# A change to a kernel

A Trainium2 kernel in Tile. Each change is traced through the code before it is run; then its result is given, and at the end why.

## The inputs

From the reference program:

~~~python
D_MODEL = 2048
BATCH = 1
SEQ = 256
DEPTH = 1
HEAD_DIM = 128
MLA_HEADS = D_MODEL // (2 * HEAD_DIM)
MOBA_HEADS = D_MODEL // (2 * HEAD_DIM)
MLA_NOPE = 128
MLA_ROPE = 64
MLA_V = 128
KV_RANK = 512
MOBA_BLOCK = 256
MOBA_TOPK = 3
Q_CHUNK = 128
MOBA_Q_CHUNK = 64
PLE_DIM = 256
ROPE_THETA = 10000.0
EPS = 1e-6
NEG = -1e30
D_FF = -(-8 * D_MODEL // (3 * 256)) * 256
MLA_Q_COLS = MLA_HEADS * (MLA_NOPE + MLA_ROPE)
MOBA_W = MOBA_HEADS * HEAD_DIM
MLA_OUT = MLA_HEADS * MLA_V
MIX_WIDTH = MLA_OUT + MOBA_W
IN_COLS = MLA_Q_COLS + KV_RANK + MLA_ROPE + 3 * MOBA_W
kernel_name = "hybrid_mla_moba_parallel_heads"
_drawn_inputs = setup_inputs
def setup_inputs(seed: int = 0) -> dict:
    key = jax.random.key(seed)
    ks = jax.random.split(key, 20)
    f32 = jnp.float32
    def w(k, shape, fan_in):
        return jax.random.normal(k, shape, f32) * (fan_in ** -0.5)
    def gain(k, shape):
        return 1.0 + 0.02 * jax.random.normal(k, shape, f32)
    x = jax.random.normal(ks[0], (BATCH, SEQ, D_MODEL), f32)
    p = jax.random.normal(ks[1], (DEPTH, BATCH, SEQ, PLE_DIM), f32)
    positions = jnp.broadcast_to(jnp.arange(SEQ, dtype=jnp.int32)[None, :], (BATCH, SEQ))
    return {
        "x": x,
        "p": p,
        "positions": positions,
        "attn_norm": gain(ks[2], (DEPTH, D_MODEL)),
        "w_in": w(ks[3], (DEPTH, D_MODEL, IN_COLS), D_MODEL),
        "kv_norm": gain(ks[4], (DEPTH, KV_RANK)),
        "w_ukv": w(ks[5], (DEPTH, KV_RANK, MLA_HEADS * (MLA_NOPE + MLA_V)), KV_RANK),
        "w_o": w(ks[6], (DEPTH, MIX_WIDTH, D_MODEL), MIX_WIDTH),
        "ffn_norm": gain(ks[7], (DEPTH, D_MODEL)),
        "w_gate": w(ks[8], (DEPTH, D_MODEL, D_FF), D_MODEL),
        "w_up": w(ks[9], (DEPTH, D_MODEL, D_FF), D_MODEL),
        "w_down": w(ks[10], (DEPTH, D_FF, D_MODEL), D_FF),
        "ple_norm": gain(ks[11], (DEPTH, D_MODEL)),
        "w_ple_gate": w(ks[12], (DEPTH, D_MODEL, D_MODEL), D_MODEL),
        "w_ple_proj": w(ks[13], (DEPTH, PLE_DIM, D_MODEL), PLE_DIM),
        "final_norm": gain(ks[14], (D_MODEL,)),
    }
def setup_inputs(seed=0):
    import zlib
    import numpy as np
    out = dict(_drawn_inputs(seed))
    spreads = {}
    factors = {'attn_norm': 8.0, 'kv_norm': 8.0, 'ffn_norm': 4.21, 'ple_norm': 8.0, 'final_norm': 2.786}
    for name, (base, spread) in spreads.items():
        noise = np.random.default_rng([zlib.crc32(name.encode()), seed]).standard_normal(out[name].shape)
        drawn = base * np.exp(spread * noise) if base else spread * noise
        out[name] = __import__('jax').numpy.asarray(drawn.astype(out[name].dtype))
    for name, factor in factors.items():
        out[name] = (out[name] * factor).astype(out[name].dtype)
    return out
~~~

## The kernel

This version passes the check below. Parts that the changes do not touch are left out, as marked.

~~~python
from contextlib import ExitStack
from functools import partial
import concourse.bass as bass
import concourse.tile as tile
from concourse import mybir
from concourse._compat import with_exitstack
F32 = mybir.dt.float32
F32R = mybir.dt.float32r
BF = mybir.dt.bfloat16
I32 = mybir.dt.int32
AF = mybir.ActivationFunctionType
ALU = mybir.AluOpType
AX = mybir.AxisListType
PSUM = bass.MemoryType.PSUM
SEQ, D = 256, 2048
NT = SEQ // 128
KD = D // 128
HM, HB = 8, 8
NOPE, ROPE, DH = 128, 64, 128
RANK, PLE, DFF = 512, 256, 5632
C_KV = HM * (NOPE + ROPE)
C_PE = C_KV + RANK
C_QB = C_PE + ROPE
C_KB = C_QB + HB * DH
C_VB = C_KB + HB * DH
EPS = 1e-6
NEG = -1e30
MAGIC = 12582912.0
TWO_PI = 6.283185307179586
@with_exitstack
def kernel_body(ctx, tc, x, p, positions, attn_norm, w_in, kv_norm, w_ukv, w_o, ffn_norm,
# ... lines 32 to 35 left out
    const = ctx.enter_context(tc.tile_pool(name="const", bufs=1))
    wpool = ctx.enter_context(tc.tile_pool(name="wpool", bufs=3))
    big = ctx.enter_context(tc.tile_pool(name="big", bufs=1))
    work = ctx.enter_context(tc.tile_pool(name="work", bufs=2))
    small = ctx.enter_context(tc.tile_pool(name="small", bufs=2))
    dram = ctx.enter_context(tc.tile_pool(name="dram", bufs=1, space=bass.MemoryType.DRAM))
    psum = ctx.enter_context(tc.tile_pool(name="psum", bufs=1, space=PSUM))
    bank = [psum.tile([128, 512], F32, name=f"bank{i}") for i in range(8)]
    B = {"acc": bank[0:4], "rot": bank[4:8], "next": 0}
    def obank():
        b = B["rot"][B["next"] % len(B["rot"])]
        B["next"] += 1
        return b
    def swap_banks():
        n, rot = B["next"] % len(B["rot"]), B["rot"]
        B["acc"], B["rot"], B["next"] = rot[n:] + rot[:n], B["acc"], 0
    aT = [big.tile([128, KD, SEQ], F32R, name=f"aT{i}") for i in range(2)]
    xt = big.tile([128, NT, D], F32, name="x", tag="xh")
    x_v = x.rearrange("b (t q) d -> q (b t) d", q=128)
    def load_x(dst, c0, c1):
        nc.sync.dma_start(dst[:, :, c0:c1], x_v[:, :, c0:c1])
    jp = big.tile([128, 128], I32, name="jp", tag="vb")
    nc.gpsimd.iota(jp, pattern=[[1, 128]], base=0, channel_multiplier=-1)
    tabs = big.tile([128, 768], F32, name="tabs", tag="tabs")
    cos, sin = (tabs[:, i:i + 128].rearrange("q (t f) -> q t f", t=NT) for i in (0, 128))
    kpeT, inv, growa, growb = tabs[:, 256:512], tabs[:, 512:576], tabs[0:16, 640:768], tabs[0:36, 640:768]
    mask = big.tile([128, 384], F32, name="mask", tag="mask")
    nc.sync.dma_start(growa, attn_norm.rearrange("o (k q) -> (o k) q", q=128))
    load_x(xt, 0, 256)
    posi = const.tile([128, NT], I32, name="posi")
    def load_small():
        nc.gpsimd.tensor_copy(inv[:, 0:1], xt[:, 0, 256:257])
        nc.gpsimd.dma_start(inv, bass.AP(tensor=inv_freq.tensor, offset=inv_freq.offset, ap=[[0, 128], [1, 64]]))
        nc.gpsimd.dma_start(posi, positions.rearrange("o (t q) -> q (o t)", q=128))
        for g, r0, n in ((kv_norm, 0, 4), (ffn_norm, 4, 16), (ple_norm, 20, 16)):
            nc.gpsimd.dma_start(growb[r0:r0 + n], g.rearrange("o (k q) -> (o k) q", q=128))
    warm = const.tile([128, 1], F32, name="warm0")
    nc.vector.memset(warm, 0.0)
    nc.scalar.copy(warm, warm)
    ident = const.tile([128, 128], F32, name="ident")
# ... lines 76 to 79 left out
    gain = const.tile([128, 52], F32, name="gain")
    def gains(rows, c0):
        n = rows.shape[0]
        b = obank()
        nc.tensor.transpose(b[:, 0:n], rows, ident[:n, :n])
        nc.vector.tensor_copy(gain[:, c0:c0 + n], b[:, 0:n])
    zero = work.tile([128, 512], BF, name="junk", tag="junk")
    nc.vector.memset(zero, 0.0)
    def warm_up(n):
        wb = obank()
        for _ in range(n):
            nc.tensor.matmul(wb, zero[:, 0:128], zero, start=True, stop=True)
    warm_up(4)
    gains(growa, 0)
    G_ATT, G_KV, G_FFN, G_PLE = 0, 16, 20, 36
    def split_psum(hi, lo, ps, scale=None):
        if scale is None:
            nc.scalar.copy(hi, ps)
            nc.vector.tensor_tensor(lo, ps, hi.bitcast(F32), op=ALU.subtract)
        else:
            nc.scalar.mul(hi, ps, scale)
            nc.vector.scalar_tensor_tensor(lo, ps, scale, hi.bitcast(F32), op0=ALU.mult, op1=ALU.subtract)
    def act_transpose(src, k0, g0, dst, kd0=None, scaled=False, sums=None):
        kd0 = k0 if kd0 is None else kd0
        part = src[:, :, k0 * 128:k0 * 128 + 256]
        if scaled:
            part = S["nrm"][:, (k0 // 2) % 2]
        b = obank()
        for i in range(2):
            for t in range(NT):
                nc.tensor.transpose(b[:, (2 * i + t) * 128:(2 * i + t + 1) * 128],
                                    part[:, t, i * 128:(i + 1) * 128], ident)
        if sums is None:
            both = [(dst[0][:, kd0 + i, :], dst[1][:, kd0 + i, :], b[:, i * 256:(i + 1) * 256],
                     gain[:, g0 + k0 + i:g0 + k0 + i + 1]) for i in range(2)]
            for hi, _, ps, g in both:
                nc.scalar.mul(hi, ps, g)
            for hi, lo, ps, g in both:
                nc.vector.scalar_tensor_tensor(lo, ps, g, hi.bitcast(F32), op0=ALU.mult, op1=ALU.subtract)
            return
        whole, some = S["nrm"][:, 2], S["nrm"][:, 3]
        for i in range(2):
            nc.scalar.mul(whole[:, i], b[:, i * 256:(i + 1) * 256], gain[:, g0 + k0 + i:g0 + k0 + i + 1])
        split_psum(dst[0][:, kd0:kd0 + 2, :], dst[1][:, kd0:kd0 + 2, :], whole)
        a11, a21, a12, a22 = (whole[:, i, t * 128:(t + 1) * 128] for i in range(2) for t in range(2))
        some = some.rearrange("q a (b c) -> q (a b) c", b=2)[:, 0:3]
# ... lines 126 to 128 left out
        tt(some[:, 2], a21, a11, op=ALU.subtract)
        tt(sums[2], a12, some[:, 1], op=ALU.subtract)
        split_psum(sums[0], sums[1], some)
    def square_sum(src, acc):
        junk = work.tile([128, 512], BF, name="junk", tag="junk")
        nc.scalar.activation(junk[:, :src.shape[-1]], src, AF.Square, accum_out=acc)
    def make_rstd(ss, n, name):
        nt = ss.shape[1]
        v = small.tile([128, nt], F32, name="rs_v", tag="rs_v")
        nc.vector.tensor_reduce(v, ss, axis=AX.X, op=ALU.add)
        nc.vector.tensor_scalar(v, v, 1.0 / n, EPS, op0=ALU.mult, op1=ALU.add)
        s = small.tile([128, nt], F32, name="rs_s", tag="rs_s")
        nc.scalar.activation(s, v, AF.Sqrt)
        y = small.tile([128, nt], F32, name="rs_y", tag="rs_y")
        nc.vector.reciprocal(y, s)
        e = small.tile([128, nt], F32, name="rs_e", tag="rs_e")
# ... lines 145 to 147 left out
        r = const.tile([128, nt], F32, name=name)
# ... lines 149 to 151 left out
    class Unit:
        pass
    def group(name, srcs, ks, chunks, lhs, evac, pool=None, singles=0, per=2, sums=None, sevens=(), adding=(),
              order=None, swap=False, bank0=0, deep=False, into=None):
        pairs = [ks[i:i + 1] for i in range(singles)] + [ks[i:i + per] for i in range(singles, len(ks), per)]
        st = {"banks": None, "begun": set()}
        for i, pr in enumerate(pairs):
            u = Unit()
            u.name, u.srcs, u.ks, u.chunks, u.lhs, u.st = name, srcs, pr, chunks, lhs, st
            u.first, u.last, u.evac, u.pool = i == 0, i == len(pairs) - 1, evac, pool
            u.order = order or [(c, t) for c in range(len(chunks)) for t in range(NT)]
            u.idx, u.store, u.again, u.into = i, None, None, into
            u.strassen, u.sevens_first, u.sevens_end = i in sevens, i in sevens[:1], i in sevens[-1:]
            u.mixed, u.sums, u.swap, u.bank0, u.deep, u.adding = len(sevens) > 0, sums, swap, bank0, deep, i in adding
            units.append(u)
    raw = {}
    RING = 12
    raws = [wpool.tile([128, 2048], F32, name=f"raw{i}", tag=f"raw{i}", bufs=1) for i in range(3)]
    ring = [wpool.tile([128, RING * 512], F32R, name=f"ring{p}", tag=f"ring{p}", bufs=1) for p in "hl"]
    more = []
    asking = [-1]
    def load(i):
        if i >= len(units) or units[i].again or i in raw:
            return
        u = units[i]
        u.asked = asking[0]
        n = sum(c1 - c0 for _, c0, c1 in u.srcs)
        nk = len(u.ks)
        if u.raw >= len(raws):
            raws.append(big.tile([128, 2048], F32, name=f"raw{u.raw}", tag=f"f1{'hl'[u.raw - 3]}"))
        r = raws[u.raw][:, 0:nk * n].rearrange("q (k c) -> q k c", k=nk)
        o = 0
        for w, c0, c1 in u.srcs:
            k0 = u.ks[0]
            nc.sync.dma_start(r[:, :, o:o + c1 - c0],
                              w[k0 * 128:(k0 + nk) * 128, c0:c1].rearrange("(k q) c -> q k c", q=128))
            o += c1 - c0
        raw[i] = r
# ... lines 190 to 192 left out
    def plan(wide):
        last, at = {}, 0
        def job(i, kind, kks, places):
            nonlocal at
            u, jb = units[i], Job()
            jb.unit, jb.kind, jb.kks, jb.turn, jb.first = i, kind, kks, len(turns), None
            if u.store:
                jb.wait = len(turns) - 3
            else:
                top = (RING + 8 if wide + 14 <= i < back else RING + 4) if u.deep else RING
                while at >= top or any(at < x < at + places for x in (RING, RING + 4)) or at + places > top:
                    at = 0 if at + 1 >= top else at + 1
                jb.first = at
                jb.wait = max(last.get(x, -1) for x in range(at, at + places))
                for x in range(at, at + places):
                    last[x] = len(turns)
                at += places
            jobs.append(jb)
            return jb
        order = [0, 1, 2]
        back = next(i for i, u in enumerate(units) if u.name == "dl0")
        for i, u in enumerate(units):
# ... lines 215 to 217 left out
            if i == wide:
                at = 12
            if i == wide + 3:
                order = [3, 4] + order
            u.raw = order.pop(0)
            order.append(u.raw)
            nch, nk = len(u.chunks), len(u.ks)
            if u.strassen:
                todo = [[("11 22", (0,), 2)], [("21", (0,), 1)], [("t1 t3", (0,), 2)], [("t4 t2", (0,), 2)]]
            elif u.store or u.adding or not u.mixed:
                todo = [[("", tuple(range(nk)), nk * nch)]]
            else:
                todo = [[("", (kk,), nch)] for kk in range(nk)]
# ... lines 231 to 235 left out
    def parts_of(jb):
        u = units[jb.unit]
        if not hasattr(jb, "h"):
# ... lines 239 to 242 left out
            elif jb.first >= RING:
                if not more:
                    more.extend(big.tile([128, 2048], F32R, name=f"more{p}", tag=f"f2{p}") for p in "hl")
                o = (jb.first - RING) * 512
                if o >= 2048 and len(more) == 2:
                    most = big.tile([128, 2, 2048], F32R, name="most", tag="xh")
# ... lines 249 to 253 left out
            for j, kk in enumerate(jb.kks if not jb.kind else ()):
                u.parts = getattr(u, "parts", {})
                u.parts[kk] = [x[:, j * c:j * c + c] for x in hl]
        return jb.h, jb.l
    def raw_of(jb):
        f = raw[jb.unit].rearrange("q k c -> q (k c)")
        c = f.shape[1] // len(units[jb.unit].ks)
        if jb.kind == "11 22":
            return quarters(jb)[:, 0:4:3]
        c0, c1 = {"21": (1024, 1536), "t1 t3": (0, 1024), "t4 t2": (1024, 2048),
                  "": (jb.kks[0] * c, (jb.kks[-1] + 1) * c)}[jb.kind]
        return f[:, c0:c1]
    def quarters(jb):
        return raw[jb.unit].rearrange("q k (a c) -> q (k a) c", a=2)
    def by_row_tile(n, *aps):
        n = max([n] + [x.shape[1] for x in aps if len(x.shape) == 3])
        return [x.rearrange("q (k c) -> q k c", k=n) if len(x.shape) == 2 else x for x in aps]
    def split_hi(jb, c0=0, c1=None, n=1):
        h, l, r = by_row_tile(n, *parts_of(jb), raw_of(jb))
        if units[jb.unit].adding:
            nc.scalar.mul(l, r, -1.0)
            nc.gpsimd.dma_start(l, r, accum_op=ALU.add)
        nc.scalar.copy(h[:, :, c0:c1], r[:, :, c0:c1])
    def split_lo(jb, c0=0, c1=None, n=1):
        if units[jb.unit].adding:
            return
        h, l, r = by_row_tile(n, *parts_of(jb), raw_of(jb))
        tt = nc.vector.tensor_tensor
        tt(l[:, :, c0:c1], r[:, :, c0:c1], h[:, :, c0:c1].bitcast(F32), op=ALU.subtract)
        if jb.kind == "21":
            f = quarters(jb)
            tt(f[:, 0:2], f[:, 1:2].to_broadcast([128, 2, 512]), f[:, 0:4:3], op=ALU.subtract)
            tt(f[:, 3], f[:, 3], f[:, 0], op=ALU.subtract)
            tt(f[:, 2], f[:, 2], f[:, 3], op=ALU.subtract)
    def split(jb):
        split_hi(jb)
        split_lo(jb)
    def three(b, xs, h, l, start, stop):
        xh, xl = xs
        nc.tensor.matmul(b, xh, h, start=start, stop=False)
        nc.tensor.matmul(b, xl, h, start=False, stop=False)
        nc.tensor.matmul(b, xh, l, start=False, stop=stop)
    def take_banks(u):
        banks = u.st["banks"] = u.st["banks"] or {}
        for j, ct in enumerate(u.order):
            if ct not in banks:
                banks[ct] = B["acc"][(j + u.bank0) % 4] if u.pool is None else obank()
    def begins(u, key):
        new = key not in u.st["begun"]
        u.st["begun"].add(key)
        return new
    def product(u, kks):
        end = u.last and kks[-1] == len(u.ks) - 1
        take_banks(u)
        parts = u.parts if not u.again else units[u.again].parts
        for c, t in u.order:
            c0, c1 = u.chunks[c]
            b = u.st["banks"][c, t][:, 0:c1 - c0]
            for kk in kks:
                h, l = parts[kk]
                three(b, u.lhs(u.ks[kk], t), h[:, c0:c1], l[:, c0:c1], begins(u, (c, t)), end and kk == kks[-1])
            if end:
                if u.mixed and u.into is None and not isinstance(u.evac, partial):
                    us = S["U"][:, t, c0:c1]
                    nc.vector.tensor_tensor(us, us, b, op=ALU.add)
                    u.evac(c, t, c0, c1, us)
                else:
                    u.evac(c, t, c0, c1, b)
        if end and u.mixed:
            B["acc"], B["rot"], B["next"] = u.st["free"], [u.st["banks"][ct] for ct in u.order], 0
        elif end and u.swap:
            swap_banks()
    def seven(u, turn):
        st = u.st
        if turn == 0 and u.sevens_first:
            take_banks(u)
            n = B["next"] % 4
            st["free"] = B["rot"][n:] + B["rot"][:n]
            B["rot"], B["next"] = [st["banks"][1, 1]] if u.first else [], 0
            st.update(zip(("m1", "m7", "m5", "m6"), st["free"]))
        h, l = u.turns[turn][0].h, u.turns[turn][0].l
        k = u.ks[0]
        a11, a12, a22 = u.lhs(k, 0), u.lhs(k + 1, 0), u.lhs(k + 1, 1)
        s1, s2, s3, s4 = (u.sums(k, j) for j in range(4))
        todo = (((0, "m1", a11), (1, "m3", s4)), ((0, "m2", a12),), ((1, "m7", s3), (0, "m5", s1)),
                ((1, "m6", s2), (0, "m4", a22)))[turn]
        alone = {"m2": (0, 0), "m3": (1, 0), "m4": (0, 1)}
        for q, m, xs in todo:
            b = st["banks"][alone[m]] if m in alone else st[m]
            three(b, xs, h[:, 512 * q:512 * q + 512], l[:, 512 * q:512 * q + 512], begins(u, alone.get(m, m)),
                  u.sevens_end and m not in alone)
        if turn == 3 and u.sevens_end:
            U = S["U"] = big.tile([128, NT, 1024], F32, name="U", tag="vb")
            c1, c2 = U[:, :, 0:512], U[:, :, 512:1024]
            tt = nc.vector.tensor_tensor
            nc.scalar.copy(c1[:, 0], st["m1"])
            tt(c2[:, 0], c1[:, 0], st["m6"], op=ALU.add)
            tt(c1[:, 1], c2[:, 0], st["m7"], op=ALU.add)
            tt(c2[:, 0], c2[:, 0], st["m5"], op=ALU.add)
            tt(c2[:, 1], c1[:, 1], st["m5"], op=ALU.add)
            B["rot"], B["next"] = st["free"], 0
            if u.into is not None:
                def join(hs=S["h"][:, :, u.into:u.into + 1024]):
                    tt(hs, hs, U, op=ALU.add)
                    yield 1
                add(join())
    def sums_of(parts, k0, pairs, at, tag="vb", dst=aT):
        for n, kk in enumerate(pairs):
            both = big.tile([128, 2, 2, SEQ], F32, name="both", tag=tag)
            whole, some = both[:, 0], both[:, 1]
            h, l = (x[:, kk - k0:kk - k0 + 2] for x in parts)
            tt = nc.vector.tensor_tensor
            tt(whole, h.bitcast(F32), l.bitcast(F32), op=ALU.add)
            a11, a21, a12, a22 = (whole[:, i, t * 128:(t + 1) * 128] for i in range(2) for t in range(2))
            hi, lo = (dst[i][:, at + 2 * n:at + 2 * n + 2] for i in range(2))
            four = some.rearrange("q a (b c) -> q (a b) c", b=2)
            tt(four[:, 0], a21, a22, op=ALU.add)
            tt(four[:, 1], four[:, 0], a11, op=ALU.subtract)
            tt(four[:, 2], a21, a11, op=ALU.subtract)
            tt(four[:, 3], a12, four[:, 1], op=ALU.subtract)
            split_psum(hi, lo, some)
            yield 1
    def sum_at(pairs, at):
        def f(k, j):
            o = at + 2 * pairs.index(k) + j // 2
            return tuple(aT[i][:, o, j % 2 * 128:j % 2 * 128 + 128] for i in range(2))
        return f
    tasks, posts = [], []
    def add(gen, wait=0, front=False):
        tasks.insert(0 if front else len(tasks), [wait, gen])
    def step():
        for tk in list(tasks):
            if tk[0] > 0:
                tk[0] -= 1
                continue
            try:
                d = next(tk[1])
                tk[0] = (d or 1) - 1
            except StopIteration:
                tasks.remove(tk)
    def lhs_of(tiles):
        return lambda k, t: (tiles[0][:, k, t * 128:(t + 1) * 128], tiles[1][:, k, t * 128:(t + 1) * 128])
    def rotary_tables():
        pos = const.tile([128, NT], F32, name="pos")
        nc.gpsimd.tensor_copy(pos, posi)
        scr = work.tile([128, 4, NT, 64], F32, name="ra", tag="ra", bufs=1)
        ang, n, nh, pr = (scr[:, i] for i in range(4))
        eng = nc.gpsimd
        for t in range(NT):
            eng.tensor_scalar(ang[:, t], inv, pos[:, t:t + 1], None, op0=ALU.mult)
        eng.tensor_scalar(n, ang, 1.0 / TWO_PI, MAGIC, op0=ALU.mult, op1=ALU.add)
        eng.tensor_scalar(n, n, MAGIC, None, op0=ALU.subtract)
# ... lines 406 to 408 left out
        import numpy as np
        rest, parts = TWO_PI, []
        for _ in range(3):
            c = float(np.floor(rest / 2.0 ** (np.floor(np.log2(rest)) - 10)) * 2.0 ** (np.floor(np.log2(rest)) - 10))
            parts.append(c)
            rest -= c
        parts.append(float(np.float32(rest)))
        for c in parts:
            for m in (nh, n):
                eng.tensor_scalar(pr, m, -c, None, op0=ALU.mult)
                eng.tensor_tensor(ang, ang, pr, op=ALU.add)
        yield 3
        PI = 3.1415925
# ... lines 422 to 427 left out
    def rope(x1, x2, cs, sn, shape, o1=None, o2=None):
# ... lines 429 to 434 left out
        a = work.tile([128, 512], F32, name="ra", tag="ra", bufs=1)
# ... lines 436 to 446 left out
    att = big.tile([128, 3072], F32, name="att", tag="att")
    turn = {"P": 0, "pT": 0}
    rb_tile, kp_tile = att[:, 2304:2816], att[:, 2816:3072]
    def attention_tile(kind):
        n = turn[kind]
        turn[kind] += 1
        o = (n % 4) * 384 if kind == "P" else 1536 + (n % 2) * 384
        return att[:, o:o + 384]
    def scores(scale, qT, kT, qpe, pT):
# ... lines 456 to 462 left out
        P = attention_tile("P")
        nc.vector.scalar_tensor_tensor(P, s[:, 0:384], scale, mask, op0=ALU.mult, op1=ALU.add)
        nm = small.tile([128, 2], F32, name="nm", tag="nm")
        sm = small.tile([128, 2], F32, name="sm", tag="sm")
# ... lines 467 to 473 left out
        ri = small.tile([128, 2], F32, name="ri", tag="ri")
# ... lines 475 to 482 left out
    def values(v, pT, oT):
        o = obank()
        nc.tensor.matmul(o[:, 0:256], v(0), pT[:, 0:256], start=True, stop=False)
        nc.tensor.matmul(o[:, 128:256], v(1), pT[:, 256:384], start=False, stop=True)
        split_psum(oT[0], oT[1], o[:, 0:256])
    def head_mla(half, i):
        hh = 4 * half + i
        st = S["kv", half]
        t = []
        def alloc():
            t.append(attention_tile("pT"))
            return t[0]
        yield from scores((NOPE + ROPE) ** -0.5, S["qk"][0][:, hh], S["qk"][1][:, hh],
                          S["qpT"][:, half, i], alloc)
        yield 1
        values(lambda kt: st[:, kt, i * 256 + 128:i * 256 + 256], t[0],
               (S["oM"][0][:, hh, :], S["oM"][1][:, hh, :]))
        S["done"] += 1
    def head_moba(hh):
        def alloc():
            if "pTb" not in S:
                S["pTb"] = big.tile([128, 8, 384], F32, name="pTb", tag="xh")
            return S["pTb"][:, hh]
        yield from scores(DH ** -0.5, S["qk"][0][:, hh], S["qk"][1][:, hh], None, alloc)
        yield 1
        S["doneB"] += 1
    S = {"done": 0, "doneB": 0}
    ssx = const.tile([128, NT, 4], F32, name="ssx")
    ssc = const.tile([128, NT, 1], F32, name="ssc")
    def x_stats(j):
        for t in range(NT):
            square_sum(xt[:, t, j * 512:(j + 1) * 512], ssx[:, t, j:j + 1])
    def prologue():
        for k in range(2, KD, 2):
# ... lines 517 to 522 left out
            if k == 14:
                def rx():
                    S["rx"] = make_rstd(ssx, D, "rx")
                posts.append(rx)
            act_transpose(xt, k, G_ATT, aT)
            yield
    def stage_tile(n):
        return big.tile([128, NT, n], F32, name="stage", tag="stage")
    def cs_b(tab, t, nh, half):
        src = tab[:, t, ::(64 // half)] if half != 64 else tab[:, t, :]
        return src[:, None, :].to_broadcast([128, nh, half])
    def after_ga():
        def g():
            st = S["ga"]
            S["qpT"] = big.tile([128, 2, 4, SEQ], F32, name="qpT", tag="f1l")
            ckt = big.tile([128, 2, 4, SEQ], F32R, name="ckvT", tag="f1h")
            ck = [ckt[:, 0], ckt[:, 1]]
            S["ckvT"] = ck
            for t in range(NT):
                square_sum(st[:, t, 0:512], ssc[:, t, 0:1])
            kp = kp_tile.rearrange("q (t a b) -> q t a b", t=NT, a=2)
            pe = st[:, :, 512:576]
            for i in range(2):
                rope(pe[:, :, 0:32], pe[:, :, 32:64], cos[:, :, ::2], sin[:, :, ::2], [128, NT, 32],
                     kp[:, :, i, 0:32], kp[:, :, i, 32:64])
            yield 1
            S["rc"] = make_rstd(ssc, RANK, "rc")
            act_transpose(st, 0, G_KV, ck)
            act_transpose(st, 2, G_KV, ck)
            yield 1
            b = obank()
            for t in range(NT):
                nc.tensor.transpose(b[:, t * 128:(t + 1) * 128], kp[:, t].rearrange("q a b -> q (a b)"), ident)
            nc.scalar.copy(kpeT, b[:, 0:256])
        add(g())
    def transpose_heads(src, col, n, dst):
        for i0 in range(0, n, 2):
            b = obank()
            for i in range(2):
                for t in range(NT):
                    nc.tensor.transpose(b[:, (2 * i + t) * 128:(2 * i + t + 1) * 128],
                                        src[:, t, col(i0 + i):col(i0 + i) + 128], ident)
            nc.scalar.copy(dst[:, i0:i0 + 2, :], b.rearrange("q (a s) -> q a s", a=2))
            yield 1
    def qk_tile():
        if "qk" not in S:
            S["qk"] = [big.tile([128, 8, SEQ], F32, name=f"qk{i}", tag=f"f2{'hl'[i]}") for i in range(2)]
        return S["qk"]
    def after_q_mla(half):
        def g():
            st = S["q"]
            qk = qk_tile()
            qpT = S["qpT"][:, half]
            qp = qpT[:, 0:2].rearrange("q i s -> q (i s)").rearrange("q (t h r) -> q t h r", t=NT, h=4)
            s4 = st.rearrange("q t (h r) -> q t h r", h=4)
            for t in range(NT):
                rope(s4[:, t, :, 128:160], s4[:, t, :, 160:192], cs_b(cos, t, 4, 32), cs_b(sin, t, 4, 32),
                     [128, 4, 32], qp[:, t, :, 0:32], qp[:, t, :, 32:64])
            yield 1
            yield from transpose_heads(st, lambda i: i * 192, 4, qk[0][:, 4 * half:4 * half + 4])
            b = obank()
            for j in range(2):
                for t in range(NT):
                    nc.tensor.transpose(b[:, (2 * j + t) * 128:(2 * j + t + 1) * 128],
                                        qp[:, t, 2 * j:2 * j + 2, :].rearrange("q a b -> q (a b)"), ident)
            for i in range(2):
                nc.gpsimd.memset(qpT[64 - 64 * i:128 - 64 * i, i::2], 0.0)
                nc.scalar.copy(qpT[64 * i:64 * i + 64, i::2], b[64 * i:64 * i + 64].rearrange("q (h s) -> q h s", h=2))
        add(g())
    def after_kv(half):
        def g():
            st = S["kv", half]
            qk = S["qk"]
            yield 1
            yield from transpose_heads(st, lambda i: i * 256, 4, qk[1][:, 4 * half:4 * half + 4])
            yield 1
            for i in range(4):
                add(head_mla(half, i), 0, True)
                yield 1
        add(g())
    OUT_SUMS = (4, 6)
    def out_sums():
        st = big.tile([128, 2, 4, SEQ], F32R, name="osums", tag="stage")
        S["osums"] = [st[:, i] for i in range(2)]
        yield from sums_of(S["oM"], 0, OUT_SUMS, 0, "f1h", S["osums"])
    def o_sums(k, j):
        o = 2 * OUT_SUMS.index(k) + j // 2
        return tuple(S["osums"][i][:, o, j % 2 * 128:j % 2 * 128 + 128] for i in range(2))
    def after_qk_moba(half):
        def g():
            st = S["qkb"]
            qk = S["qk"]
            s8 = st.rearrange("q t (h r) -> q t h r", r=128)
            for h0 in (0, 4):
                for t in range(NT):
                    sh = s8[:, t, h0:h0 + 4]
                    rope(sh[:, :, 0:64], sh[:, :, 64:128], cs_b(cos, t, 4, 64), cs_b(sin, t, 4, 64), [128, 4, 64])
                    yield 1
            yield 1
            while S["done"] < 4 + 4 * half:
                yield 1
            q = transpose_heads(st, lambda i: i * 128, 4, qk[0][:, 4 * half:4 * half + 4])
            k = transpose_heads(st, lambda i: 512 + i * 128, 4, qk[1][:, 4 * half:4 * half + 4])
            for _ in zip(q, k):
                yield 1
            if half:
                add(out_sums(), 0)
            while S["done"] < 8:
                yield 1
            for i in range(4):
                add(head_moba(4 * half + i), 0, True)
                if half == 0 or i != 1:
                    yield 1
        add(g())
    def parts_tile(name, slot, shape=(8, SEQ)):
        return [big.tile([128, *shape], F32R, name=name + s, tag=f"{slot}{s}") for s in "hl"]
    def after_v_moba():
        def g():
            S["oB"] = parts_tile("oB", "f1")
            v = S["vb"]
            for hh in range(8):
                while S["doneB"] <= hh:
                    yield 1
                values(lambda kt: v[:, kt, hh * 128:(hh + 1) * 128], S["pTb"][:, hh],
                       (S["oB"][0][:, hh, :], S["oB"][1][:, hh, :]))
                if hh % 2 == 1:
                    yield 1
            S["h"] = big.tile([128, NT, D], F32, name="h", tag="xh")
            for j in range(4):
                if j == 2:
                    yield 1
                load_x(S["h"], j * 512, j * 512 + 512)
        add(g(), 1)
    def simple_evac(key, alloc, rstd, after, nb=4):
        left = {"n": nb}
        def f(c, t, c0, c1, b):
            if left["n"] == nb:
                S[key] = alloc()
            nc.scalar.mul(S[key][:, t, c0:c1], b, S[rstd][:, t:t + 1])
            left["n"] -= 1
            if left["n"] == 0:
                after()
        return f
    wi, wu, wo = w_in[0], w_ukv[0], w_o[0]
    K16 = list(range(KD))
    C2 = [(0, 512), (512, 1024)]
    a_l = lhs_of(aT)
    def kv_alloc(half):
        if "uv" not in S:
            S["uv"] = big.tile([128, 2, NT, 1024], F32, name="uv", tag="xh")
        return S["uv"][:, half]
    def oM_alloc():
        S["oM"] = parts_tile("oM", "f0")
    oM_alloc()
    def ck_l(k, t):
        return lhs_of(S["ckvT"])(k, t)
    def ga_evac(c, t, c0, c1, b):
        if "ga" not in S:
            S["ga"] = stage_tile(576)
            S["vb"] = big.tile([128, NT, 1024], F32, name="vb", tag="vb")
        r = S["rx"][:, t:t + 1]
        if c == 0:
            nc.scalar.mul(S["ga"][:, t, 0:512], b, r)
        else:
            nc.scalar.mul(S["ga"][:, t, 512:576], b[:, 0:64], r)
            nc.scalar.mul(S["vb"][:, t, 0:384], b[:, 64:448], r)
            if t == 1:
                after_ga()
    group("ga", [(wi, C_KV, C_QB), (wi, C_VB, C_VB + 384)], K16, [(0, 512), (512, 960)], a_l, ga_evac, singles=2)
    def q0_evac(c, t, c0, c1, b):
        if (c, t) == (0, 0):
            S["q"] = stage_tile(768)
        r = S["rx"][:, t:t + 1]
        nc.scalar.mul(S["q"][:, t, c0:min(c1, 768)], b[:, 0:min(c1, 768) - c0], r)
        if c:
            nc.scalar.mul(S["vb"][:, t, 768:1024], b[:, 256:512], r)
            if t:
                after_q_mla(0)
    def q1_evac(c, t, c0, c1, b):
        if t == 0:
            S["q"] = stage_tile(768)
            nc.scalar.copy(S["q"][:, :, 0:256], S["vb"][:, :, 768:1024])
        nc.scalar.mul(S["q"][:, t, 256:768], b, S["rx"][:, t:t + 1])
        if t:
            after_q_mla(1)
# ... lines 708 to 717 left out
    def v_evac(c, t, c0, c1, b):
        nc.scalar.mul(S["vb"][:, t, 384 + c0:384 + c1], b, S["rx"][:, t:t + 1])
        if (c, t) == (1, 1):
            after_v_moba()
    group("v", [(wi, C_VB + 384, C_VB + 1024)], K16, [(0, 320), (320, 640)], a_l, v_evac)
    def o_l(k, t):
        tl = S["oM"] if k < 8 else S["oB"]
        return lhs_of(tl)(k % 8, t)
    ssh = const.tile([128, NT, 4], F32, name="ssh")
    ssp = const.tile([128, NT, 4], F32, name="ssp")
    ssf = const.tile([128, NT, 5], F32, name="ssf")
    def add_evac(col0, ss, after):
        left = {"n": 4}
        def f(c, t, c0, c1, b):
            h = S["h"]
            hs = h[:, t, col0 + c0:col0 + c1]
            nc.vector.tensor_tensor(hs, hs, b, op=ALU.add)
            if ss is not None:
                q = (col0 + c0) // 512
                square_sum(hs, ss[:, t, q:q + 1])
            left["n"] -= 1
            if left["n"] == 0 and after is not None:
                after()
        return f
    def add_later(col0, after):
        left = {"n": 4}
        def f(c, t, c0, c1, b):
            if left["n"] == 4:
                S["copied"] = big.tile([128, NT, 1024], F32, name="copied", tag="vb")
            nc.scalar.copy(S["copied"][:, t, c0:c1], b)
            left["n"] -= 1
            if left["n"] == 0:
                nc.gpsimd.dma_start(S["hd"][:, :, col0:col0 + 1024], S["copied"], accum_op=ALU.add)
                if after is not None:
                    after()
        return f
    def norm_half(k0, g0, ss=None, name=None):
        def after():
            def g():
                for k in range(k0, k0 + 8, 2):
                    act_transpose(S["h"], k, g0, aT)
                    if k == k0 and ss is not None:
                        S[name] = make_rstd(ss, D, name)
                    if k % 4 == 2:
                        yield 1
            add(g(), 1)
        return after
    SEVENS = 6
    def ffn_norm_half(k0):
        def after():
            def g():
                if k0 == 0:
                    S["nrm"] = stage_tile(1024).rearrange("q t (a b) -> q (t a) b", a=2).rearrange(
                        "q n (u v) -> q n u v", u=2)
                    S["sums"] = big.tile([128, 2, 4, 3, 128], F32R, name="sums", tag="att")
                    sums4 = big.tile([128, 2, 3, 128], F32R, name="sums4", tag="tabs")
                    S["sums"] = [[S["sums"][:, i, n] for n in range(4)] + [sums4[:, i]] for i in range(2)]
                    s4 = [big.tile([128, 2, 128], F32, name=f"s4{x}", tag=x) for x in ("vb", "s4b")]
                    S["s4"] = [x[:, i] for x in s4 for i in range(2)]
                    S["rs"] = make_rstd(ssh[:, :, 0:2], D // 2, "rs")
                    yield 1
                def scale(k):
                    for t in range(NT):
                        nc.scalar.mul(S["nrm"][:, (k // 2) % 2, t], S["h"][:, t, k * 128:k * 128 + 256], S["rs"][:, t:t + 1])
                if k0:
                    s4 = work.tile([128, 2, 128], F32, name="s4c", tag="junk")
                    S["s4"] += [s4[:, i] for i in range(2)]
                    S["sums"][0].append(work.tile([128, 3, 128], F32R, name="sums5h", tag="ra", bufs=1))
                    S["sums"][1].append(big.tile([128, 3, 128], F32R, name="sums5l", tag="mask"))
                scale(k0)
                if k0:
                    scale(k0 + 2)
                yield 1
                for k in range(k0, k0 + 8, 2):
                    sums = [*(S["sums"][i][k // 2] for i in range(2)), S["s4"][k // 2]] if k // 2 < SEVENS else None
                    act_transpose(S["h"], k, G_FFN, aT, scaled=True, sums=sums)
                    nx = k + (4 if k0 else 2)
                    if nx < k0 + 8:
                        scale(nx)
                    if k == 14:
                        rf = make_rstd(ssh, D, "rf0")
                        S["rf"] = const.tile([128, NT], F32, name="rf")
                        nc.vector.reciprocal(S["rf"], S["rs"])
                        nc.vector.tensor_tensor(S["rf"], S["rf"], rf, op=ALU.mult)
                    yield 1
                if k0:
                    S["hd"] = dram.tile([128, NT, D], F32, name="hd")
                    yield 2
                    for n in range(4):
                        nc.sync.dma_start(S["hd"][:, :, n * 512:n * 512 + 512], S["h"][:, :, n * 512:n * 512 + 512])
                        yield 1
            add(g(), 1 if k0 == 0 else 0)
        return after
    def a_sums(k, j):
        if j == 3:
            return tuple(aT[i][:, k, 128:256] for i in range(2))
        return tuple(S["sums"][i][k // 2][:, j] for i in range(2))
    def fourth_sums(*pairs):
        for n in pairs:
            split_psum(*(aT[i][:, 2 * n, 128:256] for i in range(2)), S["s4"][n])
    OUT = '0 1 4 5 S2 S3 6 7'.split()
    group("wo0", [(wo, 0, 1024)], [2 * int(x.strip("S")) + i for x in OUT for i in range(2)], C2, o_l,
          add_evac(0, ssh, ffn_norm_half(0)), sevens=tuple(i for i, x in enumerate(OUT) if x[0] == "S"),
          sums=o_sums, order=[(0, 0), (1, 0), (0, 1), (1, 1)], into=0)
    group("wo1", [(wo, 1024, 2048)], K16, C2, o_l, add_evac(1024, ssh, ffn_norm_half(8)), swap=True, deep=True)
    ffT = {}
    def gate_evac(c, t, c0, c1, b):
        if "ff" not in S:
            S["ff"] = stage_tile(1024)
        nc.scalar.activation(S["ff"][:, t, c0:c1], b, AF.Silu, scale=S["rf"][:, t:t + 1])
        if "ready" not in S and (c, t) == (1, 1):
            S["ready"] = True
            fourth_sums(0, 1)
    def gate_add(ci, c, t, c0, c1, b):
        if "ff" not in S:
            S["ff"] = stage_tile(1024)
        nc.scalar.copy(S["ff"][:, t, c0:c1], b)
        if (c, t) == (1, 1):
            if ci == 1:
                fourth_sums(*(5,))
            nc.gpsimd.dma_start(S["ff"], S["U"], accum_op=ALU.add)
            def silu():
                for i in range(NT):
                    nc.scalar.activation(S["ff"][:, i], S["ff"][:, i], AF.Silu, scale=S["rf"][:, i:i + 1])
                yield 1
            add(silu(), 4)
    def up_evac(ci, n, nb):
        left = {"n": nb}
        def f(c, t, c0, c1, b, off=0):
            st = S["ff"][:, t, c0 - off:c1 - off]
            nc.vector.scalar_tensor_tensor(st, b, S["rf"][:, t:t + 1], st, op0=ALU.mult, op1=ALU.mult)
            left["n"] -= 1
            if left["n"] == 0:
                if ci == 0:
                    fourth_sums(*(2, 3, 4))
                turned = ff_transpose(ci, n, S.pop("ff"))
                if 0 < ci < 5:
                    S["turned"] = turned
                else:
                    add(turned, 2 if ci else 1)
        return f
    def ff_transpose(ci, n, st):
        if ci == 5:
            ft = big.tile([128, 2, 6, SEQ], F32R, name="ffT", tag="att")
# ... lines 862 to 873 left out
    def ff_l(k, t):
        ci, kk = divmod(k, 8)
        return lhs_of(ffT[ci])(kk, t)
    wg, wup, wd = w_gate[0], w_up[0], w_down[0]
    def mixed(name, order=((0, 0), (1, 0), (0, 1), (1, 1))):
        pairs = {'g0': '0 1 2 3 4 5 6 7', 'u0': '6 7 S0 S1 2 3 4 5', 'g1': '6 5 S0 S1 S2 S3 S4 7'}.get(name, '6 S0 S1 S2 S3 S4 S5 7').split()
        n = [int(x.strip("S+")) for x in pairs]
        sevens = tuple(i for i, x in enumerate(pairs) if x[0] == "S")
        return dict(ks=[2 * x + i for x in n for i in range(2)], chunks=C2, lhs=a_l, sums=a_sums, sevens=sevens,
                    adding=tuple(i for i, x in enumerate(pairs) if x[-1] == "+"), order=list(order) if sevens else None,
                    swap=not sevens, deep=True)
    def gate(ci):
        group(f"g{ci}", [(wg, ci * 1024, ci * 1024 + 1024)], evac=partial(gate_add, ci) if ci else gate_evac, **mixed(f"g{ci}"))
    def up(ci):
        group(f"u{ci}", [(wup, ci * 1024, ci * 1024 + 1024)], evac=up_evac(ci, 1024, 4), **mixed(f"u{ci}"))
    def gate_up(ci):
        c0 = ci * 1024
        ue = up_evac(ci, 512, 2)
        def both(c, t, a0, a1, b):
            if c == 0:
                gate_evac(c, t, a0, a1, b)
            else:
                ue(c, t, a0, a1, b, 512)
        group(f"gu{ci}", [(wg, c0, DFF), (wup, c0, DFF)], evac=both,
              **mixed(f"gu{ci}"))
    def down(k0, k1, name, ss=None, after=(None, None), halves=(0, 1)):
        for hc in halves:
            group(f"{name}{hc}", [(wd, hc * 1024, hc * 1024 + 1024)], list(range(k0, k1)), C2, ff_l,
                  (add_evac(hc * 1024, ss, after[hc]) if ss is not None else add_later(hc * 1024, after[hc])), swap=True, deep=True,
                  adding={0: (), 1: (3,)}[hc] if name != "dl" else ())
# ... lines 904 to 911 left out
    def h_back():
        S["h"] = big.tile([128, NT, D], F32, name="h", tag="xh")
        nc.gpsimd.dma_start(S["h"], S["hd"])
    down(32, 44, "dl", ssp, [norm_half(8 * hc, G_PLE, ssp if hc else None, "rp") for hc in range(2)])
    def p_l(k, t):
        return lhs_of([ffT[5][0][:, 4:6], ffT[5][1][:, 4:6]])(k, t)
    p_v = p[0, 0].rearrange("(t q) e -> q t e", q=128)
    def p_load():
        st = work.tile([128, NT, PLE], F32, name="ra", tag="ra", bufs=1)
        nc.sync.dma_start(st, p_v)
        fg = big.tile([128, D], F32, name="fg", tag="vb")
# ... lines 923 to 932 left out
    PE_B = {}
    def pe_evac(hc):
        def f(c, t, c0, c1, b):
            for o in range(0, 1024, 512):
                if c0 == o:
                    PE_B[hc * 1024 + c0, t] = b
        return f
    def pg_bank(b, t, col, n, off=0):
        st = S["sg"][:, t, col % 1024:col % 1024 + n]
        hs = S["h"][:, t, col:col + n]
        nc.scalar.activation(st, b[:, off:off + n], AF.Sigmoid, scale=S["rp"][:, t:t + 1])
        nc.vector.tensor_tensor(st, st, PE_B[col // 512 * 512, t][:, off:off + n], op=ALU.mult)
        nc.vector.tensor_tensor(hs, hs, st, op=ALU.add)
    def h_stats(t, col, n, i):
        square_sum(S["h"][:, t, col:col + n], ssf[:, t, i:i + 1])
    def times_gain(t, col):
        hs = S["h"][:, t, col:col + 512]
        nc.vector.tensor_tensor(hs, hs, S["fg"][:, col:col + 512], op=ALU.mult)
    def pg_evac(base):
        def f(c, t, c0, c1, b):
            if "sg" not in S:
                S["sg"] = stage_tile(1024)
            col = base + c0
            pg_bank(b, t, col, 512)
            def later():
                h_stats(t, col, 512, col // 512)
                yield 2
                times_gain(t, col)
            add(later(), 1)
            if base == 0 and (c, t) == (1, 1):
                S.pop("sg")
        return f
    def pg_last(c, t, c0, c1, b):
        h, col = S["h"], 1536
        v0 = small.tile([128, 1], F32, name="v0", tag="v0")
# ... lines 968 to 971 left out
        warm = small.tile([128, 1], F32, name="warm", tag="warm")
# ... lines 973 to 977 left out
        v1 = small.tile([128, 1], F32, name="v1", tag="v1")
        nc.vector.scalar_tensor_tensor(v1, ssf[:, t, 3:4], 1.0 / D, v0, op0=ALU.mult, op1=ALU.add)
        v = small.tile([128, 1], F32, name="v", tag="v")
        nc.vector.scalar_tensor_tensor(v, ssf[:, t, 4:5], 1.0 / D, v1, op0=ALU.mult, op1=ALU.add)
        s = small.tile([128, 1], F32, name="s", tag="s")
        nc.scalar.activation(s, v, AF.Sqrt)
        y = small.tile([128, 1], F32, name="y", tag="y")
        nc.vector.reciprocal(y, s)
        e = small.tile([128, 1], F32, name="e", tag="e")
# ... lines 987 to 990 left out
        r = small.tile([128, 1], F32, name="r", tag="r")
# ... lines 992 to 1006 left out
    for t in range(NT):
        for i in range(4):
            if t:
# ... lines 1010 to 1012 left out
                units.append(u)
            units[n0 + 4 * t + i].order = [(0, t)]
            units[n0 + 4 * t + i].store = (None, "f2", None, "f0")[i] if not t else None
            units[n0 + 4 * t + i].bank0 = 2 + t
    wide = next(i for i, u in enumerate(units) if u.name == "g0")
    plan(wide)
    load(0)
    load(1)
    load_x(xt, 256, 512)
    load(2)
    load_small()
    load_x(xt, 512, 768)
    first = []
    for k in range(2):
        b = obank()
        first.append(b)
        for t in range(NT):
            nc.tensor.transpose(b[:, t * 128:(t + 1) * 128], xt[:, t, k * 128:(k + 1) * 128], ident)
    warm_up(4)
    split_psum(aT[0][:, 0, :], aT[1][:, 0, :], first[0][:, 0:256], gain[:, 0:1])
    split_hi(jobs[0], 0, 512)
    split_lo(jobs[0], 0, 512)
    split_psum(aT[0][:, 1, :], aT[1][:, 1, :], first[1][:, 0:256], gain[:, 1:2])
    split_hi(jobs[0], 512, 960)
    split_lo(jobs[0], 512, 960)
    split(jobs[1])
    add(prologue(), 1)
    def high_parts(todo):
        ahead = [jb for jb in todo if not (jb.kind in ("t1 t3", "t4 t2") and any(
            x.unit == jb.unit and x.kind in ("11 22", "21") for x in todo))]
        for jb in ahead:
            split_hi(jb)
        return ahead
    nxt, j = 2, 0
    for i, u in enumerate(units):
        asking[0] = i
        load(i + 3)
        if i < 5:
            load_x(xt, 768 + 256 * i, 1024 + 256 * i)
        if u.name == "dl0" and u.idx == 1:
            h_back()
        if u.name == "dl0" and u.idx == 2:
            add(p_load())
        for n in range(max(1, len(u.turns))):
            todo, late = [], []
            while nxt < len(jobs) and jobs[nxt].wait < j and jobs[nxt].unit <= i + (3 if i > 1 else 1) and \
                    (jobs[nxt].unit <= i + 2 or i >= wide and units[jobs[nxt].unit].asked < i) and \
                    not (u.sevens_end and 0 <= n < 3 and jobs[nxt].unit > i + 1):
                todo.append(jobs[nxt])
                nxt += 1
            if "mid" in S and not u.strassen and u.mixed or u.sevens_end and n == 3:
                late = [jb for jb in todo if jb.turn > j]
                todo = [jb for jb in todo if jb.turn <= j]
            ahead = high_parts(todo) if i >= 5 else []
            if i == 2:
                product(u, [0])
            if n % 2 == 0 or u.name == "wo0" and u.idx < 4:
                step()
            for jb in todo:
                if i < 3:
                    for c0, c1 in units[jb.unit].chunks:
                        split_hi(jb, c0, c1, len(jb.kks))
                        split_lo(jb, c0, c1, len(jb.kks))
                    continue
                if jb not in ahead:
                    split_hi(jb)
                split_lo(jb)
            while posts:
                posts.pop()()
            if u.strassen:
                seven(u, n)
            elif i == 2:
                product(u, [1])
            else:
                product(u, [kk for jb in u.turns[n] for kk in jb.kks] if u.turns else range(len(u.ks)))
            if "mid" in S and not u.strassen and u.mixed and 2 * u.idx + n >= 0 and len([*S["mid"]]) >= 0:
                S.pop("mid")
            ahead = high_parts(late)
# ... lines 1091 to 1098 left out
_INS = ["x", "p", "positions", "attn_norm", "w_in", "kv_norm", "w_ukv", "w_o", "ffn_norm", "w_gate", "w_up",
        "w_down", "ple_norm", "w_ple_gate", "w_ple_proj", "final_norm"]
def kernel(**inputs):
    import numpy as np
    import concourse.bacc as bacc
    from concourse.bass_utils import run_bass_kernel_spmd
    nc = bacc.Bacc("TRN2", target_bir_lowering=False, num_devices=1)
    arrays, args = {}, []
    for name in _INS:
        a = np.ascontiguousarray(inputs[name])
        arrays[f"in_{name}"] = a
        args.append(nc.dram_tensor(f"in_{name}", a.shape, mybir.dt.from_np(a.dtype), kind="ExternalInput").ap())
    inv = (10000.0 ** (-(np.arange(64, dtype=np.float64) * 2.0 / 128.0))).astype(np.float32).reshape(1, 64)
    arrays["in_inv_freq"] = inv
    args.append(nc.dram_tensor("in_inv_freq", inv.shape, mybir.dt.from_np(inv.dtype), kind="ExternalInput").ap())
    o = nc.dram_tensor("out_h", (1, SEQ, D), F32, kind="ExternalOutput").ap()
# ... lines 1115 to 1119 left out
~~~

## The check

Each version is built for the chip and then run in the instruction-level simulator with its race detector on. The run must end, and the outputs must be finite and agree with the reference within bounds. A version can fail by a data race, a semaphore race, a deadlock, NaN or inf, wrong values, a read of memory that it has not written, or a refusal by the build. The simulator fills memory that was never written with NaN and refuses most reads of bytes that still belong to an earlier tile. Tile gives a tile its slot at its first write; tiles of one tag take their slots in the order in which the code first writes them, while other ready work may be reordered; a deadlock over slots is found when the kernel is built.

## Change 1, to the kernel above

~~~diff
--- before.py
+++ after.py
@@ -357,7 +357,7 @@
                     tt(hs, hs, U, op=ALU.add)
                     yield 1
                 add(join())
-    def sums_of(parts, k0, pairs, at, tag="vb", dst=aT):
+    def sums_of(parts, k0, pairs, at, tag="vb"):
         for n, kk in enumerate(pairs):
             both = big.tile([128, 2, 2, SEQ], F32, name="both", tag=tag)
             whole, some = both[:, 0], both[:, 1]
@@ -365,7 +365,7 @@
             tt = nc.vector.tensor_tensor
             tt(whole, h.bitcast(F32), l.bitcast(F32), op=ALU.add)
             a11, a21, a12, a22 = (whole[:, i, t * 128:(t + 1) * 128] for i in range(2) for t in range(2))
-            hi, lo = (dst[i][:, at + 2 * n:at + 2 * n + 2] for i in range(2))
+            hi, lo = (aT[i][:, at + 2 * n:at + 2 * n + 2] for i in range(2))
             four = some.rearrange("q a (b c) -> q (a b) c", b=2)
             tt(four[:, 0], a21, a22, op=ALU.add)
             tt(four[:, 1], four[:, 0], a11, op=ALU.subtract)
@@ -600,14 +600,6 @@
                 add(head_mla(half, i), 0, True)
                 yield 1
         add(g())
-    OUT_SUMS = (4, 6)
-    def out_sums():
-        st = big.tile([128, 2, 4, SEQ], F32R, name="osums", tag="stage")
-        S["osums"] = [st[:, i] for i in range(2)]
-        yield from sums_of(S["oM"], 0, OUT_SUMS, 0, "f1h", S["osums"])
-    def o_sums(k, j):
-        o = 2 * OUT_SUMS.index(k) + j // 2
-        return tuple(S["osums"][i][:, o, j % 2 * 128:j % 2 * 128 + 128] for i in range(2))
     def after_qk_moba(half):
         def g():
             st = S["qkb"]
@@ -625,8 +617,6 @@
             k = transpose_heads(st, lambda i: 512 + i * 128, 4, qk[1][:, 4 * half:4 * half + 4])
             for _ in zip(q, k):
                 yield 1
-            if half:
-                add(out_sums(), 0)
             while S["done"] < 8:
                 yield 1
             for i in range(4):
@@ -815,10 +805,11 @@
     def fourth_sums(*pairs):
         for n in pairs:
             split_psum(*(aT[i][:, 2 * n, 128:256] for i in range(2)), S["s4"][n])
-    OUT = '0 1 4 5 S2 S3 6 7'.split()
+    OUT = '0 1 4 5 S2 6 S3 7'.split()
+    OUT_SUMS = (4, 6)
     group("wo0", [(wo, 0, 1024)], [2 * int(x.strip("S")) + i for x in OUT for i in range(2)], C2, o_l,
           add_evac(0, ssh, ffn_norm_half(0)), sevens=tuple(i for i, x in enumerate(OUT) if x[0] == "S"),
-          sums=o_sums, order=[(0, 0), (1, 0), (0, 1), (1, 1)], into=0)
+          sums=sum_at(OUT_SUMS, 0), order=[(0, 0), (1, 0), (0, 1), (1, 1)], into=0)
     group("wo1", [(wo, 1024, 2048)], K16, C2, o_l, add_evac(1024, ssh, ffn_norm_half(8)), swap=True, deep=True)
     ffT = {}
     def gate_evac(c, t, c0, c1, b):
@@ -1047,6 +1038,8 @@
     for i, u in enumerate(units):
         asking[0] = i
         load(i + 3)
+        if u.name == "wo0" and u.idx == 0:
+            add(sums_of(S["oM"], 0, OUT_SUMS, 0, "stage"), 4)
         if i < 5:
             load_x(xt, 768 + 256 * i, 1024 + 256 * i)
         if u.name == "dl0" and u.idx == 1:
~~~

### Trace

1. Hunks in order.
 - `sums_of` loses the parameter `dst`, and `hi, lo` are now always slices of `aT`.
 - `OUT_SUMS`, `out_sums` and `o_sums` go, and with them the tile `osums` (tag `stage`) and a `both` in tag `f1h`.
 - `after_qk_moba` no longer adds `out_sums()`.
 - `OUT` becomes `0 1 4 5 S2 6 S3 7`, so the Strassen units of wo0 are idx 4 and 6 rather than 4 and 5. `sums` becomes `sum_at(OUT_SUMS, 0)`.
 - At wo0 idx 0 the main loop adds `sums_of(S["oM"], 0, OUT_SUMS, 0, "stage")` with wait 4. It touches `aT[0..1][:, 0:4]` and tag `stage`.

2. Are the sums written before they are read? wo0 idx 0-3 are mixed and not Strassen, with two turns each, and `u.name == "wo0" and u.idx < 4` steps on both turns. The steps are then 1,2 (idx 0), 3,4 (idx 1), 5,6 (idx 2), 7,8 (idx 3). The wait of 4 is used up in steps 1-4, because each decrement does `continue`. Step 5 emits the pair at k=4 and step 6 the pair at k=6. Unit idx 4 calls `seven` after step 9. The writes come first in code.

3. Do the indices agree? The writer uses `at + 2 * n`, so k=4 goes to rows 0,1 of `aT` and k=6 to rows 2,3. `four` is `(a b)` over `some`, so sum j sits in row j//2, half j%2. The reader uses `o = at + 2 * pairs.index(k) + j // 2` and `j % 2 * 128`. `seven` passes `k = u.ks[0]`, which is 4 for S2 and 6 for S3. They agree.

4. Is anything in `aT` rows 0-3 still needed? The last user of `a_l` before wo0 is group v, whose last product is emitted before wo0 idx 0. wo0 and wo1 use `o_l`. The next writer is `ffn_norm_half(0)`, added by the last evacuation of wo0, after both `seven` units. Tile orders a write after earlier reads of one tile, so both hazards get waits. The data path is the same ScalarE copy and VectorE subtract into F32R that `act_transpose` uses on `aT`.

5. Is `S["oM"]` full at step 5? The half-1 generator of `after_qk_moba` still loops `while S["done"] < 4 + 4 * half`, that is 8, before its transposes. If it is added at the end of the group before v, it takes four rope yields, one bare yield and two transpose yields in the eight v units. Its first head is added in v idx 7. All eight MLA heads are thus emitted before wo0.

6. Tag `stage`: `both` is [128,2,2,256] F32, 4 KiB per partition, inside the 8 KiB slot of `stage_tile(1024)`. The earlier holder `qkb` has its last reads in the half-1 transposes, emitted in v. The second `both` follows the first, whose accessors are all emitted within one trip. `nrm` comes after wo0. No later access to an older holder remains, so no slot cycle forms.

7. Pair 6 (oB heads 4,5) moves from idx 6 to idx 5. Is it written in time? Its first product now follows step 8+2+1 = 11; before it followed step 13. `scores` is partly left out, so let its yields be y. Head 4 first runs in step 1 and counts as done in step y+2; heads 5 and 6 in y+3; head 7 in y+4. `after_v_moba` emits values for heads 4,5 by about max(4, y+3), and `S["h"]` at y+5. In the passing version `join(hs=S["h"]...` was evaluated at idx 5 turn 3, after step 12, so y is at most 7 and y+3 is at most 10. That is below 11.

8. Non-adjacent Strassen units and banks. At idx 4 turn 0, `u.first` is false, so `B["rot"]` becomes `[]`, and any `obank()` would divide by zero until idx 6 turn 3 restores it. Steps inside that window are 10, 11, 12 and 13; formerly 10-12. Values end by y+4 ≤ 11. Is step 11 then a clash? The passing code had step 11 in the same empty window, so y+4 must be at most 9 there. The added step 13 has no attention work left, and `product` at idx 5 calls `take_banks`, which finds all four keys already present.

9. Accumulation at idx 5: `begins` returns False for all four (c, t), so `start=False` keeps the sums in progress in banks (0,0), (1,0), (0,1) and (1,1). m1, m5, m6 and m7 live in the four `free` banks, which idx 5 does not write. `sevens` is (4, 6): idx 4 starts the m banks and idx 6 stops them. The Trainium skill's PSUM page says a first_mm clears the written bits of the whole bank on the quadrants it writes. Each group here has its own bank, so none clears another's bits.

10. The ring, with `plan` partly left out. Take wo0 at place 0. Turns t0-t7 take [0,1] to [10,11] and then [0,1], [2,3]. S2 takes t8 [4,5], t9 [6], t10 [7,8], t11 [9,10]. Pair 6 skips place 11: t12 [0,1] waits on t6, t13 [2,3] on t7. S3: t14 [4,5] waits on t8, t15 on t9, t16 on t10, t17 [9,10] on t11. Pair 7 waits on t12 and t13. Starts at 4 or 8 give the same distances except for the skip.

11. Three raw tiles rotate, so `load(i + 3)` at the top of unit i overwrites unit i's raw. Are all of a unit's jobs split by then? S2's last wait is t5, met in idx 3. Pair 6's are t6 and t7, met at j=8, idx 4. S3's last is t11, met at j=12, idx 5 turn 0, where `unit <= i+2` holds. Pair 7's are t12 and t13, met at j=14, idx 6, where the `sevens_end` clause blocks only units beyond i+1. wo1's first job [4..7] waits on t16 and comes at idx 6 turn 3 as `late`. All are in time.

12. `join` now starts later: added at idx 6 turn 3 with wait 0, it runs in the step at idx 7 turn 0, before the final evacuation of idx 7 adds to `h` and calls `square_sum`. The statistics therefore see the Strassen part. `U` (tag `vb`) follows the last read of v by `values`, and `s4` in `vb` follows `join`.

13. Removed waits: `both` in `f1h` sat between `ckvT` and `oB`; `oB` now follows `ckvT` directly, whose reads are all emitted by the kv groups. No printed line still names `o_sums` or `dst=`. Where `S["mid"]` is set is left out; the printed lines move jobs between `todo` and `late`, and after a `product` they run it to its end with `[*S["mid"]]` and pop it.

14. No fault follows from the printed lines. The riskiest new access is the read of oB heads 4,5 at idx 5, closed by the bound from `join(hs=S["h"]...`; next comes the empty `rot` across the extra step 13. The forecast is a pass, with the hidden parts of `plan` and `S["mid"]` as the remaining doubt.

Verdict before the run: it passes the check (chance of passing: 84 in 100).

### Result

The version passed the check.

## Why change 1 passed

A near version deadlocked:

~~~text
DeadlockException: Deadlock detected!
Tile both_2245 (needed by I-2246, InstTensorTensor from kernel.py::366) is waiting for a slot of tag 'f1h' of pool 'big' (bufs=1); all of that tag's slots are held by oBh_2203.
If the tiles on a line above must be live at the same time, raise bufs= for their tag or give some of them another tag.
  line 1115, in kernel: with tile.TileContext(nc) as tc:
~~~

From that version to this one:

~~~diff
--- before.py
+++ after.py
@@ -358,5 +358,5 @@
                     yield 1
                 add(join())
-    def sums_of(parts, k0, pairs, at, tag="vb", dst=aT):
+    def sums_of(parts, k0, pairs, at, tag="vb"):
         for n, kk in enumerate(pairs):
             both = big.tile([128, 2, 2, SEQ], F32, name="both", tag=tag)
@@ -366,5 +366,5 @@
             tt(whole, h.bitcast(F32), l.bitcast(F32), op=ALU.add)
             a11, a21, a12, a22 = (whole[:, i, t * 128:(t + 1) * 128] for i in range(2) for t in range(2))
-            hi, lo = (dst[i][:, at + 2 * n:at + 2 * n + 2] for i in range(2))
+            hi, lo = (aT[i][:, at + 2 * n:at + 2 * n + 2] for i in range(2))
             four = some.rearrange("q a (b c) -> q (a b) c", b=2)
             tt(four[:, 0], a21, a22, op=ALU.add)
@@ -601,12 +601,4 @@
                 yield 1
         add(g())
-    OUT_SUMS = (4, 6)
-    def out_sums():
-        st = big.tile([128, 2, 4, SEQ], F32R, name="osums", tag="stage")
-        S["osums"] = [st[:, i] for i in range(2)]
-        yield from sums_of(S["oM"], 0, OUT_SUMS, 0, "f1h", S["osums"])
-    def o_sums(k, j):
-        o = 2 * OUT_SUMS.index(k) + j // 2
-        return tuple(S["osums"][i][:, o, j % 2 * 128:j % 2 * 128 + 128] for i in range(2))
     def after_qk_moba(half):
         def g():
@@ -626,6 +618,4 @@
             for _ in zip(q, k):
                 yield 1
-            if half:
-                add(out_sums(), 2)
             while S["done"] < 8:
                 yield 1
@@ -816,8 +806,9 @@
         for n in pairs:
             split_psum(*(aT[i][:, 2 * n, 128:256] for i in range(2)), S["s4"][n])
-    OUT = '0 1 4 5 S2 S3 6 7'.split()
+    OUT = '0 1 4 5 S2 6 S3 7'.split()
+    OUT_SUMS = (4, 6)
     group("wo0", [(wo, 0, 1024)], [2 * int(x.strip("S")) + i for x in OUT for i in range(2)], C2, o_l,
           add_evac(0, ssh, ffn_norm_half(0)), sevens=tuple(i for i, x in enumerate(OUT) if x[0] == "S"),
-          sums=o_sums, order=[(0, 0), (1, 0), (0, 1), (1, 1)], into=0)
+          sums=sum_at(OUT_SUMS, 0), order=[(0, 0), (1, 0), (0, 1), (1, 1)], into=0)
     group("wo1", [(wo, 1024, 2048)], K16, C2, o_l, add_evac(1024, ssh, ffn_norm_half(8)), swap=True, deep=True)
     ffT = {}
@@ -1048,4 +1039,6 @@
         asking[0] = i
         load(i + 3)
+        if u.name == "wo0" and u.idx == 0:
+            add(sums_of(S["oM"], 0, OUT_SUMS, 0, "stage"), 4)
         if i < 5:
             load_x(xt, 768 + 256 * i, 1024 + 256 * i)
~~~

The easiest place to break was the temporary `both`. Tile must give it a slot before the Strassen units of wo0 run, and those units come before the last products that read `oB`.

In the near version `both` uses `"f1h"` and the generator is queued by `add(out_sums(), 2)`. A `both` is therefore first written after `oBh`, which has the same one-slot tag. The message says this: `both_2245` waits for `f1h`, held by `oBh_2203`. `oBh` is freed only after the wo0 and wo1 products for k of 8 and above. Likely the circle closes through TensorE's program order: products behind the Strassen units cannot run until those units have sums, and the sums need `both`. The message names the waiting tile, its tag and the holder, but not the rest of the circle.

The version here takes `both` from `"stage"` in `add(sums_of(S["oM"], 0, OUT_SUMS, 0, "stage"), 4)` and writes the sums into `aT`. The last readers of the earlier `stage` tile are the half-1 transposes, emitted during v; the next printed `stage` tile, behind `nrm`, comes after wo0. No tile that holds `stage` ahead of a `both` waits for a Strassen unit. The deciding rule, slots given in first-write order, is a stated rule of Tile, and the message shows it at work. The kernel before the change also used `f1h`, protected by `add(out_sums(), 0)`, which put both temporaries ahead of `oB`.

On a chip. No chip run of this version is shown, and a pass in the simulator leaves that open.

The trace in hindsight. The forecast was right. Step 6 decided it: `both` goes to `stage`, its earlier holder is read out during v, and `nrm` comes only after wo0. Step 13 noticed that `both` had stood between `ckvT` and `oB` in `f1h`, without saying that this order was what avoided a deadlock. Steps 7 and 8 rest on the unseen yields of `scores`, bounded soundly from the earlier kernel. Steps 10 and 11 rest on the partly left-out `plan`, and step 13 on where `S["mid"]` is set; the pass settles those doubts for this checker.

To carry over. When a temporary in a one-slot tag moves to another tag or a later task step, list that tag's tiles in first-write order and check that the holder's last reader does not sit behind work that needs the temporary.
